# A change to a kernel

A Trainium2 kernel in Tile. Each change is traced through the code before it is run; then its result is given, and at the end why.

## The inputs

From the reference program:

~~~python
D_MODEL = 2048
BATCH = 1
SEQ = 256
DEPTH = 1
DIFF_HEADS = 8
DIFF_D = 64
NSA_HEADS = 8
NSA_KV = 2
NSA_GROUP = NSA_HEADS // NSA_KV
NSA_DK = 128
NSA_DV = 128
CMP_LEN = 32
CMP_STRIDE = 16
CMP_HIDDEN = 256
SLC_LEN = 64
SLC_TOPK = 16
WINDOW = 512
N_BUCKETS = 32
MAX_DISTANCE = 128
D_FF = 5632
CONV_W = 3
Q_BLOCK = 128
EPS = 1e-6
NEG = -1e30
FORCE = 1e30
TINY = 1e-30
DIFF_QK = DIFF_HEADS * 2 * DIFF_D
DIFF_V = DIFF_HEADS * 2 * DIFF_D
NSA_Q = NSA_HEADS * NSA_DK
NSA_K = NSA_KV * NSA_DK
NSA_V = NSA_KV * NSA_DV
N_GATES = NSA_HEADS * 3
SPLIT_SIZES = (DIFF_QK, DIFF_QK, DIFF_V, NSA_Q, NSA_K, NSA_V, NSA_K, NSA_V, NSA_K, NSA_V, N_GATES)
IN_COLS = 2 * DIFF_QK + DIFF_V + NSA_Q + 3 * (NSA_K + NSA_V) + N_GATES
MIX_WIDTH = DIFF_HEADS * 2 * DIFF_D + NSA_HEADS * NSA_DV
N_MIXERS = 2
N_A_LAYERS = (DEPTH + N_MIXERS - 1) // N_MIXERS
N_B_LAYERS = DEPTH // N_MIXERS
HGRN_EXPAND = 128
HGRN_HEADS = D_MODEL // HGRN_EXPAND
HGRN_KEY_DIM = HGRN_HEADS * HGRN_EXPAND
def setup_inputs(seed=0):
    out = dict(first_inputs(seed))
    for name, value in second_inputs(seed + 1).items():
        if name != "x":
            out[name + "_2"] = value
    return out
def setup_inputs(seed=0):
    import zlib
    import numpy as np
    out = dict(_drawn_inputs(seed))
    spreads = {}
    factors = {'lambda_q2': 51.384,
     'cmp_pos_k': 8.0,
     'conv_b': 5.499,
     'hgrn_gnorm_2': 16.437,
     'norm_pre_mix_2': 3.585,
     'norm_post_mix_2': 4.931,
     'norm_pre_ffn_2': 4.331,
     'norm_post_ffn_2': 23.139}
    for name, (base, spread) in spreads.items():
        noise = np.random.default_rng([zlib.crc32(name.encode()), seed]).standard_normal(out[name].shape)
        drawn = base * np.exp(spread * noise) if base else spread * noise
        out[name] = __import__('jax').numpy.asarray(drawn.astype(out[name].dtype))
    for name, factor in factors.items():
        out[name] = (out[name] * factor).astype(out[name].dtype)
    return out
~~~

## The kernel

This version passes the check below. Parts that the changes do not touch are left out, as marked.

~~~python
import math
from collections import deque
from contextlib import ExitStack
import numpy as np
import concourse.bass as bass
import concourse.tile as tile
from concourse import mybir
from concourse._compat import with_exitstack
F32 = mybir.dt.float32
F32R = mybir.dt.float32r
I32 = mybir.dt.int32
AF = mybir.ActivationFunctionType
ALU = mybir.AluOpType
AX = mybir.AxisListType
P = 128
T = 256
D = 2048
KB = D // P
DFF = 5632
FB = DFF // P
EPS = 1e-6
NEG = -1e30
TINY = 1e-30
LAM_INIT = 0.8 - 0.6 * math.exp(-0.3 * 0)
NCMP = 15
WAVE = 8
CH = 512
UNIT = 1024
VW = [408, 384, 384, 384]
LEVELS = [1, 2, 4, 8, 16, 32, 64]
LOAD_AHEAD = 4
SPLIT_AHEAD = 2
TICK = 4
STAG = 1
def view(t, off, dims):
    a = t if isinstance(t, bass.AP) else t[:]
    return bass.AP(tensor=a.tensor, offset=a.offset + off, ap=[list(a.ap[0])] + [list(d) for d in dims])
class Background:
    def __init__(self):
        self.tasks = deque()
        self.count = 0
    def add(self, gen):
        self.tasks.append(gen)
    def step(self):
        for _ in range(len(self.tasks)):
            g = self.tasks.popleft()
            try:
                next(g)
                self.tasks.append(g)
            except StopIteration:
                pass
    def tick(self):
        self.count += 1
        if self.count % TICK == 0:
            self.step()
    def flush(self):
        while self.tasks:
            self.step()
class Permits:
    def __init__(self, n):
        self.free = n
    def enter(self, n=1):
        while self.free < n:
            yield
        self.free -= n
    def leave(self, n=1):
        self.free += n
class Operand:
    def __init__(self, hi, lo, ready=False):
        self.hi, self.lo = hi, lo
        self.ready = set(range(FB)) if ready else set()
class Weights:
    def __init__(self, nc, units, ws, wh, wl):
        self.nc, self.units = nc, units
        self.ws, self.wh, self.wl = ws, wh, wl
        self.cur = self.loaded = self.done = 0
        self.raw, self.halves = {}, {}
    def load(self, i):
        ap, nkb, ncols = self.units[i]
        t = self.ws.tile([P, UNIT], F32, name="ws")[:, :nkb * ncols]
        for c in self.pieces(i):
            self.nc.sync.dma_start(t[:, c], ap[:, c])
        self.raw[i] = t
    def pieces(self, i):
        n = self.units[i][1] * self.units[i][2]
        m = n if i else n // 2
        return [slice(c, c + m) for c in range(0, n, m)]
    def split(self, i):
        _, nkb, ncols = self.units[i]
        n = nkb * ncols
        h = self.wh.tile([P, UNIT], F32R, name="wh")[:, :n]
        l = self.wl.tile([P, UNIT], F32R, name="wl")[:, :n]
        src = self.raw.pop(i)
        for c in self.pieces(i):
            self.nc.scalar.activation(h[:, c], src[:, c], AF.Copy)
            self.nc.vector.tensor_tensor(l[:, c], src[:, c], h[:, c], op=ALU.subtract)
        self.halves[i] = [t.rearrange("p (k c) -> p k c", k=nkb) for t in (h, l)]
    def ahead(self, i):
        while self.loaded < min(len(self.units), i + 1 + LOAD_AHEAD):
            self.load(self.loaded)
            self.loaded += 1
            if self.done < self.loaded - LOAD_AHEAD + SPLIT_AHEAD:
                self.split(self.done)
                self.done += 1
        while self.done < min(len(self.units), i + 1 + SPLIT_AHEAD):
            self.split(self.done)
            self.done += 1
    def take(self, ahead=True):
        i = self.cur
        self.cur += 1
        if ahead:
            self.ahead(i)
        return self.halves.pop(i)
@with_exitstack
def two_blocks(ctx: ExitStack, tc: tile.TileContext, a: dict, out: bass.AP, dbg=None):
    nc = tc.nc
    bg = Background()
    const = ctx.enter_context(tc.tile_pool(name="const", bufs=1))
    small = ctx.enter_context(tc.tile_pool(name="small", bufs=4))
    ws_p = ctx.enter_context(tc.tile_pool(name="ws", bufs=5))
    wh_p = ctx.enter_context(tc.tile_pool(name="wh", bufs=3))
    wl_p = ctx.enter_context(tc.tile_pool(name="wl", bufs=3))
    fr_p = ctx.enter_context(tc.tile_pool(name="fr", bufs=2))
    act_p = ctx.enter_context(tc.tile_pool(name="acts", bufs=1))
    ps_mm = ctx.enter_context(tc.tile_pool(name="ps_mm", bufs=4, space=bass.MemoryType.PSUM))
    ps_bg = ctx.enter_context(tc.tile_pool(name="ps_bg", bufs=4, space=bass.MemoryType.PSUM))
    dram = ctx.enter_context(tc.tile_pool(name="dram", bufs=1, space=bass.MemoryType.DRAM))
    ctx.enter_context(tc.manual_schedule())
    mm_use = {}
    mm_free = Permits(4)
    banks = Permits(4)
    lend = [0, False]
    def mm_ps(*cuts):
        if not mm_free.free and lend[0] and banks.free:
            t, owner = bg_ps(), banks
        else:
            while not mm_free.free:
                assert bg.tasks
                bg.step()
            t, owner = ps_mm.tile([P, 512], F32, name="mm"), mm_free
        owner.free -= 1
        if owner is banks:
            lend[0] -= 1
        views = [t[:, a:b] for a, b in cuts]
        left = [len(cuts), owner]
        for v in views:
            mm_use[id(v)] = (v, left)
        return views
    def evacuated(v):
        left = mm_use.pop(id(v))[1]
        left[0] -= 1
        if not left[0]:
            left[1].free += 1
            if left[1] is banks and lend[1]:
                lend[0] += 1
    def bg_ps():
        return ps_bg.tile([P, 512], F32, name="bg")
    units = []
    planned = {}
    def plan(name, count, n, ncols):
        at = planned.get(name, 0)
        planned[name] = at + count
        units.extend((a[name][u], n, ncols) for u in range(at, at + count))
    def plan_f(name):
        plan(name, 2, 8, P)
    def plan_v(name, width, nkb=KB):
        plan(name, nkb // 2, 2, width)
    HSEQ = []
    for h in range(KB):
        if h % 4 == 0:
            HSEQ.append(("v", h // 4))
        HSEQ += [(h, 0), (h, 1), (h, 2)]
        if h < KB - 4:
            HSEQ.append((h, 3))
    HSEQ += [(h, 3) for h in range(KB - 4, KB)]
    HSEQ = HSEQ[1:9] + HSEQ[:1] + HSEQ[9:]
    plan("win_w", KB, WAVE, P)
    plan_v("win_va", VW[0])
    plan("cw1", 16, 4, 2 * P)
    for i in range(8):
        if i in (1, 4, 5):
            plan_v("win_vb", VW[1])
        for j in range(3):
            plan_f("win_f")
    for mix_out, ffn, then in (("wout", "wup", "wdown"), ("hout", "f2in", "f2out")):
        if mix_out == "hout":
            plan("hin_w", KB, WAVE, P)
            for h, j in HSEQ[WAVE:]:
                if h == "v":
                    plan_v("hv", CH)
                else:
                    plan_f("hin")
        plan(mix_out + "_w", KB, 2, CH)
        for c in range(2):
            plan_v(mix_out, CH)
        plan(ffn + "_w", KB, WAVE, P)
        for i in range(2 * FB - WAVE):
            plan_f(ffn)
        for c in range(4):
            plan_v(then, CH, FB)
    W = Weights(nc, units, ws_p, wh_p, wl_p)
    def later(fn, *args, lag=1):
        def gen():
            for _ in range(lag):
                yield
            fn(*args)
        bg.add(gen())
    x = act_p.tile([P, 2, D], F32, name="x")
    def slot(s, name, shape=(P, KB, T), dtype=F32R):
        return act_p.tile(list(shape), dtype, name=name, tag=s)
    ident = const.tile([P, P], F32, name="ident")
    gains = const.tile([P, 4, KB], F32, name="gains")
    half = const.tile([P, 2], F32, name="half")
    nc.vector.memset(half, -0.5)
    ones = const.tile([P, P], F32, name="ones")
    nc.vector.memset(ones, 1.0)
    warm = const.tile([P, 2], F32, name="warm")
    nc.scalar.activation(warm, half, AF.Copy)
    xv = a["x"].rearrange("(t p) d -> p t d", t=2)
    first = ExitStack()
    ac = first.enter_context(tc.tile_pool(name="ac", bufs=1))
    xT = ac.tile([P, KB, T], F32, name="xT", tag="ml")
    nc.sync.dma_start(xT[:, 0:1, :], a["xT"][:, 0:1, :])
    nc.scalar.dma_start(gains, a["gains"])
    W.load(0)
    for k, n, then in ((1, 1, (1,)), (2, 2, (2, 3)), (4, 4, (4,))):
        nc.sync.dma_start(xT[:, k:k + n, :], a["xT"][:, k:k + n, :])
        for i in then:
            W.load(i)
    W.loaded = 5
    later(nc.sync.dma_start, ident, a["ident"], lag=8)
    def load_const(name, shape, dtype=F32, lag=0):
        t = const.tile(shape, dtype, name="c_" + name)
        if lag:
            later(nc.sync.dma_start, t, a[name], lag=lag)
        else:
            nc.gpsimd.dma_start(t, a[name])
        return t
    convw = load_const("convw", [P, 2 * FB, 3], lag=60)
    convb = load_const("convb", [P, 2 * FB], lag=60)
    f2conv = load_const("f2conv", [P, 2 * FB, 3], lag=60)
    lbr = load_const("lbr", [P, 2, KB], lag=17)
    lb = const.tile([P, 2, KB], F32, name="lb")
    lb1 = const.tile([P, 2, KB], F32, name="lb1")
    def lower_bounds():
        e = small.tile([P, 2, KB], F32, name="lbe", bufs=1)
        nc.vector.tensor_tensor(e, lbr, lbr, op=ALU.subtract)
        nc.scalar.activation(e, e, AF.Exp)
        s = small.tile([P, 2, KB], F32, name="lbs", bufs=1)
        nc.vector.reciprocal(s, e)
        nc.vector.tensor_mul(s, s, e)
        nc.vector.tensor_tensor(lb, s, s, op=ALU.subtract)
        nc.vector.tensor_scalar(lb1, lb, -1.0, 1.0, op0=ALU.mult, op1=ALU.add)
    G_PRE1, G_PREF1, G_PRE2, G_PREF2 = range(4)
    def need(src, k):
        while k not in src.ready:
            assert bg.tasks
            bg.step()
    def block(src):
        ps, = mm_ps((0, T))
        for k0 in range(0, KB, 8):
            h, l = W.take()
            for j in range(8):
                k = k0 + j
                need(src, k)
                nc.tensor.matmul(ps, h[:, j, :], src.hi[:, k, :], start=k == 0, stop=False)
                nc.tensor.matmul(ps, h[:, j, :], src.lo[:, k, :], start=False, stop=False)
                if j % 3 < 2:
                    bg.tick()
            for j in range(8):
                k = k0 + j
                nc.tensor.matmul(ps, l[:, j, :], src.hi[:, k, :], start=False, stop=k == KB - 1)
                if j % 4 == 3:
                    bg.tick()
        return ps
    def wave(src, before=None, after=None):
        pss = []
        for k in range(KB):
            if before:
                before(k)
            h, l = W.take()
            need(src, k)
            sh, sl = src.hi[:, k, :], src.lo[:, k, :]
            for b in range(WAVE):
                first = k == 0 and b % 2 == 0
                if first:
                    pss += mm_ps((0, T), (T, 2 * T))
                nc.tensor.matmul(pss[b], h[:, b, :], sh, start=first, stop=False, skip_group_check=True)
                nc.tensor.matmul(pss[b], h[:, b, :], sl, start=False, stop=False, skip_group_check=True)
                if b % 4 != 3:
                    bg.tick()
                if after and b in (0, 3):
                    after(k, b)
            for b in range(WAVE):
                nc.tensor.matmul(pss[b], l[:, b, :], sh, start=False, stop=k == KB - 1, skip_group_check=True)
                if b % 4 == 3:
                    bg.tick()
        lend[0] = 2
        return pss
    def rows_of(src, k, t, half):
        return (src.lo if half else src.hi)[:, k, t * P:(t + 1) * P]
    def v_unit(pss, src, k0, h, l, n, last):
        for j in range(n):
            need(src, k0 + j)
            for t, ps in enumerate(pss):
                nc.tensor.matmul(ps, rows_of(src, k0 + j, t, 0), h[:, j, :], start=k0 + j == 0, stop=False)
                nc.tensor.matmul(ps, rows_of(src, k0 + j, t, 1), h[:, j, :], start=False, stop=False)
                bg.tick()
        bg.tick()
        for j in range(n):
            for t, ps in enumerate(pss):
                nc.tensor.matmul(ps, rows_of(src, k0 + j, t, 0), l[:, j, :], start=False, stop=k0 + j == last)
            bg.tick()
        if n > 1:
            bg.tick()
    def v_chunk(src, width, nkb=KB, last=0):
        pss = [mm_ps((0, width))[0] for _ in range(2)]
        end = nkb - 2 * last
        for k in range(0, end, 2):
            v_unit(pss, src, k, *W.take(), 2, nkb - 1)
        held = [W.take(ahead=not i) for i in range(last)]
        for t, ps in enumerate(pss if last else ()):
            for k in range(end, nkb):
                need(src, k)
                h, l = (w[:, k % 2, :] for w in held[(k - end) // 2])
                nc.tensor.matmul(ps, rows_of(src, k, t, 0), h, start=False, stop=False)
                nc.tensor.matmul(ps, rows_of(src, k, t, 1), h, start=False, stop=False)
                nc.tensor.matmul(ps, rows_of(src, k, t, 0), l, start=False, stop=k == nkb - 1)
        return pss
    def wave_t(src):
        lend[0] = 1
        pss = [[mm_ps((0, CH))[0] for _ in range(2)] for _ in range(2)]
        for k in range(KB):
            h, l = W.take()
            for c in range(2):
                v_unit(pss[c], src, k, h[:, c:c + 1, :], l[:, c:c + 1, :], 1, KB - 1)
        lend[0] = 2
        return pss
    def rsqrt_of(ps2, scale, name):
        n = ps2.shape[-1]
        ms = small.tile([P, n], F32, name=name + "_ms")
        nc.vector.tensor_scalar(ms, ps2, scale, EPS, op0=ALU.mult, op1=ALU.add)
        r = small.tile([P, n], F32, name=name + "_r")
        nc.gpsimd.tensor_tensor(r, ms, half[:, :n], op=ALU.pow)
        return r
    def diagonals(r):
        dg = small.tile([P, 2, P], F32, name="dg", bufs=2)
        nc.vector.tensor_scalar(dg[:, 0, :], ident, r[:, 0:1], None, op0=ALU.mult)
        nc.scalar.activation(dg[:, 1, :], ident, AF.Copy, scale=r[:, 1:2])
        return dg
    def spread(dg):
        ps = bg_ps()[:, :T]
        nc.tensor.matmul(ps, ones, dg.rearrange("p a b -> p (a b)"), start=True, stop=True)
        return ps
    def total(ss, name):
        s2 = small.tile([P, 2], F32, name=name)
        nc.vector.tensor_reduce(s2, ss, axis=AX.X, op=ALU.add)
        return s2
    def head_norm(po, pool):
        ss = small.tile([P, 2], F32, name="hss")
        on = pool.tile([P, 2, P], F32, name="on")
        for t in range(2):
            nc.scalar.activation(on[:, t, :], po[:, t * P:(t + 1) * P], AF.Square, accum_out=ss[:, t:t + 1])
        yield
        rs = rsqrt_of(ss, 1.0 / P, "head")
        yield
        for t in range(2):
            nc.scalar.activation(on[:, t, :], po[:, t * P:(t + 1) * P], AF.Copy, scale=rs[:, t:t + 1])
        banks.leave()
        yield
        yield
        yield from banks.enter()
        pt = bg_ps()[:, :T]
        for t in range(2):
            nc.tensor.transpose(pt[:, t * P:(t + 1) * P], on[:, t, :], ident)
        yield
        return pt
    class Front:
        def __init__(self, g, h, xT=None):
            self.g, self.h, self.xT = g, h, xT
            self.ss = small.tile([P, 2, 4], F32, name="fss")
            self.R = self.r = None
        def make(self, k):
            if self.xT is not None:
                ps = self.xT[:, k, :]
            else:
                ps = bg_ps()[:, :T]
                for t in range(2):
                    nc.tensor.transpose(ps[:, t * P:(t + 1) * P], x[:, t, k * P:(k + 1) * P], ident)
            gk = gains[:, self.g, k:k + 1]
            nc.scalar.activation(self.h.hi[:, k, :], ps, AF.Copy, scale=gk)
            nc.vector.scalar_tensor_tensor(self.h.lo[:, k, :], ps, gk, self.h.hi[:, k, :],
                                           op0=ALU.mult, op1=ALU.subtract)
            self.h.ready.add(k)
        def squares(self, c):
            for t in range(2):
                sq = small.tile([P, CH], F32, name="sq", bufs=2)
                nc.scalar.activation(sq, x[:, t, c * CH:(c + 1) * CH], AF.Square, accum_out=self.ss[:, t, c:c + 1])
        def factor(self):
            self.r = rsqrt_of(total(self.ss, "fs"), 1.0 / D, "front")
            self.dg = diagonals(self.r)
        def finish(self):
            self.R = fr_p.tile([P, T], F32, name="R")
            nc.scalar.activation(self.R, spread(self.dg), AF.Copy)
    class Back:
        def __init__(self, name, yg):
            self.yg = yg
            self.gb = slot("B", "gb", (P, D), F32)
            g = a[name]
            nc.gpsimd.dma_start(self.gb, bass.AP(tensor=g.tensor, offset=g.offset, ap=[[0, P], [1, D]]))
            self.ss = small.tile([P, 2, 4], F32, name="bss")
            self.r = [None, None]
        def square(self, c, t, ps):
            sq = small.tile([P, CH], F32, name="sq", bufs=2)
            nc.scalar.activation(sq, ps, AF.Square, accum_out=self.ss[:, t, c:c + 1])
        def gain(self, c, t, ps):
            cols = slice(c * CH, (c + 1) * CH)
            nc.vector.tensor_mul(self.yg[:, t, cols], ps, self.gb[:, cols])
            evacuated(ps)
        def evac(self, c, pss):
            for t, ps in enumerate(pss):
                self.square(c, t, ps)
                self.gain(c, t, ps)
        def factor(self, t, ps):
            self.square(3, t, ps)
            s = small.tile([P, 1], F32, name="bs")
            nc.vector.tensor_reduce(s, self.ss[:, t, :], axis=AX.X, op=ALU.add)
            self.r[t] = rsqrt_of(s, 1.0 / D, "back")
            self.gain(3, t, ps)
        def residual(self, o, n, tiles=(0, 1)):
            for t in tiles:
                xs = x[:, t, o:o + n]
                nc.vector.scalar_tensor_tensor(xs, self.yg[:, t, o:o + n], self.r[t], xs,
                                               op0=ALU.mult, op1=ALU.add)
    def boundary(back, pss, g, h, xT=None):
# ... lines 436 to 444 left out
        def before(k):
            if back and k % 2 == 0 and k < KB - 2:
                back.residual((k + 2) * P, 2 * P)
            if not back and k == 2:
                nc.sync.dma_start(xT[:, 8:, :], a["xT"][:, 8:, :])
            if not back and k in (2, 5, 8, 10):
                c = slice((k // 3 if k < 10 else 3) * CH, (k // 3 if k < 10 else 3) * CH + CH)
                nc.scalar.dma_start(x[:, :, c], xv[:, :, c])
        def after(k, b):
            if b == 0:
                if k == 0:
                    fr.make(1)
                return
            if k < KB - 2:
                fr.make(k + 2)
            c = ({4: 0, 7: 1, 10: 2, 13: 3} if back else {6: 0, 9: 1, 12: 2, 14: 3}).get(k)
            if c is not None:
                fr.squares(c)
            if k == KB - 2:
                fr.factor()
# ... lines 465 to 467 left out
    def out_chunks(src, name, pool, tag):
        pss = wave_t(src)
        back = Back(name, pool.tile([P, 2, D], F32, name="yg", tag=tag))
        for c in range(2):
            later(back.evac, c, pss[c])
        later(back.evac, 2, v_chunk(src, CH))
        pss = v_chunk(src, CH, last=2)
        bg.flush()
        return back, pss
    with first:
        hhl = Operand(slot("A", "hh"), slot("B", "hl"))
        mhl = Operand(ac.tile([P, KB, T], F32R, name="mh"), None)
        V = ac.tile([P, 2, sum(VW)], F32, name="V")
        kT = ac.tile([P, 2, 2, T], F32, name="kT")
        pos = ac.tile([P, 2, 32], F32, name="pos")
        later(nc.sync.dma_start, pos, a["pos"], lag=12)
        subln = ac.tile([P, 1], F32, name="subln")
        later(nc.sync.dma_start, subln, a["subln"], lag=13)
        lq = ac.tile([64, 4], F32, name="lq")
        later(nc.sync.dma_start, lq, a["lq"], lag=14)
        cmask = ac.tile([P, 2, 2, NCMP], F32, name="cmask")
        later(nc.sync.dma_start, cmask, a["cmask"], lag=15)
        cw2 = ac.tile([P, 2, 2, P], F32, name="cw2")
        later(nc.sync.dma_start, cw2, a["cw2"], lag=16)
        kcc = ac.tile([P, 2 * NCMP], F32, name="kcc")
        vcc = ac.tile([NCMP, 2, P], F32, name="vcc")
        gate = ac.tile([P, 2, 24], F32, name="gate")
        lam = ac.tile([P, 1], F32, name="lam")
        g08 = ac.tile([P, 1], F32, name="g08")
        bias = ac.tile([P, 16, T], F32, name="bias", tag="bias")
        pcs = [ac.tile([P, 2, P], F32, name=f"pcs{i}") for i in range(2)]
# ... lines 499 to 501 left out
        cm = cp.enter_context(tc.tile_pool(name="cm", bufs=1))
        kcs = cm.tile([P, 2, 2, T], F32, name="kcs")
        bh = [cm.tile([P, 32, 2 * NCMP], F32R, name=f"bh{i}") for i in range(2)]
        bl = [cm.tile([P, 32, 2 * NCMP], F32R, name=f"bl{i}") for i in range(2)]
        relx = cm.tile([33, 16], F32, name="relx")
        nc.vector.memset(relx[32:33, :], NEG)
        later(nc.sync.dma_start, relx[0:32, :], a["relb"], lag=10)
        onehot = cm.tile([33, 384], F32, name="onehot")
        later(nc.sync.dma_start, onehot, a["onehot"], lag=11)
        def setup_small():
# ... lines 512 to 515 left out
            row = cm.tile([16, 384], F32, name="row")
            nc.vector.tensor_copy(row, ps[:16, :384])
            scr = dram.tile([16, P, 384], F32, name="scr")
# ... lines 519 to 526 left out
            prod = small.tile([64, 2], F32, name="lprod")
# ... lines 528 to 532 left out
            e = small.tile([P, 2], F32, name="lexp")
# ... lines 534 to 540 left out
        def evac(dst, ps, scale=1.0):
            nc.vector.scalar_tensor_tensor(dst, ps, scale, fr.R, op0=ALU.mult, op1=ALU.mult)
            evacuated(ps)
        def evac_cmp(i, g, ps):
            evac(kcs[:, i, g, :], ps)
        def gather_blocks(i):
            yield
            yield
            for g in range(2):
                b = cm.tile([P, 32, NCMP], F32, name="blk")
# ... lines 551 to 566 left out
        def gather_all():
            for i in range(2):
                yield from gather_blocks(i)
        bg.add(gather_all())
        have_v = set()
        def evac_v(pss, c):
            o = sum(VW[:c])
            for t in range(2):
                nc.scalar.activation(V[:, t, o:o + VW[c]], pss[t], AF.Copy, scale=fr.r[:, t:t + 1])
                evacuated(pss[t])
            if c == 0:
                nc.scalar.activation(gate, V[:, :, 0:24], AF.Exp, scale=-1.0)
                nc.vector.tensor_scalar(gate, gate, 1.0, None, op0=ALU.add)
                nc.vector.reciprocal(gate, gate)
            have_v.add(c)
        later(evac_v, v_chunk(hhl, VW[0]), 0)
        lend[0] = 0
        mhl.lo = ac.tile([P, KB, T], F32R, name="ml", tag="ml")
# ... lines 585 to 599 left out
        at = hp.enter_context(tc.tile_pool(name="at", bufs=2))
        q3 = hp.enter_context(tc.tile_pool(name="q3", bufs=3))
        state = set()
        def finish_cmp():
            yield
            hg = at.tile([2 * NCMP, 2, T], F32, name="hg", bufs=1)
# ... lines 606 to 614 left out
            hT = at.tile([P, 2, 2, n], F32, name="hT", bufs=1)
# ... lines 616 to 634 left out
        VS = {0: 24, 1: 24 + 256 + 512}
        VD = [24 + 256 + P * i for i in range(4)] + [24 + 256 + 512 + 256 + P * i for i in range(4)]
        def softmax_stats(n):
            return (small.tile([P, n], F32, name="mx"), small.tile([P, n], F32, name="ng"),
                    small.tile([P, n], F32, name="sm"), small.tile([P, n], F32, name="rc"))
        def score_max(dst, ps, b, mx):
            nc.vector.tensor_tensor_reduce(dst, ps, b, scale=1.0, scalar=NEG * 2, op0=ALU.add,
                                           op1=ALU.max, accum_out=mx)
        def inverse(rc, sm):
            nc.vector.tensor_scalar(rc, sm, TINY, None, op0=ALU.max)
            nc.vector.reciprocal(rc, rc)
        def split_out(kb, src, gain=1.0):
            hi, lo = mhl.hi[:, kb, :], mhl.lo[:, kb, :]
            nc.scalar.activation(hi, src, AF.Copy, scale=gain)
            yield
            nc.vector.scalar_tensor_tensor(lo, src, gain, hi, op0=ALU.mult, op1=ALU.subtract)
            mhl.ready.add(kb)
        heads = Permits(4)
        def nsa_head(i, q):
# ... lines 654 to 669 left out
            s_ = at.tile([P, 2, 384], F32, name="s_", bufs=3)
            c_ = at.tile([P, 2, NCMP], F32, name="ncs")
# ... lines 672 to 692 left out
            rg = small.tile([P, 3, 2], F32, name="rg")
# ... lines 694 to 706 left out
            for s in range(2):
# ... lines 708 to 712 left out
                d = at.tile([P, 512], F32, name="pT", bufs=4)
# ... lines 714 to 734 left out
        def diff_head(i, qk):
            bh = bias[:, i, :]
            yield from heads.enter()
            yield from banks.enter(2)
            pss = [bg_ps() for _ in range(2)]
            for m in range(2):
                r = slice(64 * m, 64 * m + 64)
                nc.tensor.matmul(pss[m][:, P:384], qk[r, 0, P:], qk[r, 1, :], start=True, stop=True)
                nc.tensor.matmul(pss[m][:, :P], qk[r, 0, :P], qk[r, 1, :P], start=True, stop=True)
            yield
            mx, ng, sm, rc = softmax_stats(4)
            s_ = at.tile([P, 2, 384], F32, name="s_", bufs=3)
            for m in range(2):
                score_max(s_[:, m, :P], pss[m][:, :P], bh[:, P:], mx[:, 2 * m:2 * m + 1])
                score_max(s_[:, m, P:], pss[m][:, P:384], bh, mx[:, 2 * m + 1:2 * m + 2])
            nc.vector.tensor_scalar(ng, mx, -1.0, None, op0=ALU.mult)
            banks.leave(2)
            yield
            for m in range(2):
                for t, (lo, hi) in enumerate(((0, P), (P, 384))):
                    j = 2 * m + t
                    nc.scalar.activation(s_[:, m, lo:hi], s_[:, m, lo:hi], AF.Exp, bias=ng[:, j:j + 1],
                                         accum_out=sm[:, j:j + 1])
            yield
            inverse(rc, sm)
            nc.vector.tensor_scalar(rc[:, 2:4], rc[:, 2:4], lam, -1.0, op0=ALU.mult, op1=ALU.mult)
            for t, (lo, hi) in enumerate(((0, P), (P, 384))):
                nc.vector.tensor_scalar(s_[:, 1, lo:hi], s_[:, 1, lo:hi], rc[:, 2 + t:3 + t], None, op0=ALU.mult)
                nc.vector.scalar_tensor_tensor(s_[:, 0, lo:hi], s_[:, 0, lo:hi], rc[:, t:t + 1], s_[:, 1, lo:hi],
                                               op0=ALU.mult, op1=ALU.add)
            yield
            yield
            yield from banks.enter()
            ps = bg_ps()
            for j in range(3):
                o = (0, P, T)[j]
                nc.tensor.transpose(ps[:, j * P:(j + 1) * P], s_[:, 0, o:o + P], ident)
            aT = at.tile([P, 512], F32, name="pT", bufs=4)
            nc.scalar.activation(aT[:, :384], ps[:, :384], AF.Copy)
            banks.leave()
            yield
            yield
            yield from banks.enter()
            po = bg_ps()
            v = slice(VD[i], VD[i] + P)
            nc.tensor.matmul(po[:, :P], aT[:, :P], V[:, 0, v], start=True, stop=True)
            nc.tensor.matmul(po[:, P:T], aT[:, P:T], V[:, 0, v], start=True, stop=False)
            nc.tensor.matmul(po[:, P:T], aT[:, T:384], V[:, 1, v], start=False, stop=True)
            yield
            pt = yield from head_norm(po, at)
            yield from split_out(2 * i + 1, pt, g08)
            banks.leave()
            heads.leave()
        def start_nsa(i, ps):
            q = q3.tile([P, T], F32, name="nq")
            evac(q, ps, P ** -0.5)
            bg.add(nsa_head(i, q))
        def start_diff(i, ps, qk, j):
            evac(qk[:, j, :], ps, 64 ** -0.5 if j == 0 else 1.0)
            if j == 1:
                bg.add(diff_head(i, qk))
        for i in range(8):
            if i in (1, 4, 5):
                c = {1: 1, 4: 2, 5: 3}[i]
                later(evac_v, v_chunk(hhl, VW[c]), c)
            later(start_nsa, i, block(hhl))
            qk = q3.tile([P, 2, T], F32, name="dqk")
            later(start_diff, i, block(hhl), qk, 0)
            later(start_diff, i, block(hhl), qk, 1)
        back, pss = out_chunks(mhl, "g_post1", ac, "bias")
        hp.close()
        hhl = Operand(slot("A", "hh"), slot("B", "hl"))
        fr, pss = boundary(back, pss, G_PREF1, hhl)
    def ffn(hhl, fr, pss, cw, cb, centred, post):
        with ExitStack() as ph:
            fc = ph.enter_context(tc.tile_pool(name="fc", bufs=1))
            ft = ph.enter_context(tc.tile_pool(name="ft", bufs=4))
            z0 = 1 if centred else 2
            zs = [fc.tile([P, T + 2], F32, name=f"z{i}") for i in range(3)]
            for z in zs:
                nc.vector.memset(z[:, 0:z0], 0.0)
                if centred:
                    nc.vector.memset(z[:, T + 1:], 0.0)
            ahl = Operand(fc.tile([P, FB, T], F32R, name="ah"), fc.tile([P, FB, T], F32R, name="al"))
            gated = {}
            lend[:] = 3, True
            def conv(i, ps):
                while not zs:
                    yield
                z = zs.pop()
                nc.vector.tensor_tensor(z[:, z0:z0 + T], ps, fr.R, op=ALU.mult)
                evacuated(ps)
                yield
                u = ft.tile([P, T], F32, name="u")
                if cb is not None:
                    nc.scalar.activation(u, z[:, 2:2 + T], AF.Identity, scale=cw[:, i, 2:3], bias=cb[:, i:i + 1])
                else:
                    nc.scalar.activation(u, z[:, 2:2 + T], AF.Copy, scale=cw[:, i, 2:3])
                yield
                for j in range(2):
                    nc.vector.scalar_tensor_tensor(u, z[:, j:j + T], cw[:, i, j:j + 1], u,
                                                   op0=ALU.mult, op1=ALU.add)
                zs.append(z)
                return u
            def gate_task(i, ps, lag=1):
                for _ in range(lag):
                    yield
                u = yield from conv(i, ps)
                yield
                yield
                s = ft.tile([P, T], F32, name="s", bufs=2)
                nc.scalar.activation(s, u, AF.Silu if centred else AF.Gelu_apprx_tanh)
                gated[i // 2] = s
            def up_task(i, ps, lag=1):
                for _ in range(lag):
                    yield
                u = yield from conv(i, ps)
                f = i // 2
                while f not in gated:
                    yield
                nc.vector.tensor_mul(u, gated.pop(f), u)
                yield
                yield
                nc.scalar.activation(ahl.hi[:, f, :], u, AF.Copy)
                yield
                nc.vector.tensor_tensor(ahl.lo[:, f, :], u, ahl.hi[:, f, :], op=ALU.subtract)
                ahl.ready.add(f)
            for i in range(WAVE):
                bg.add((up_task if i % 2 else gate_task)(i, pss[i], 1 + 6 * i))
            for i in range(WAVE, 2 * FB):
                bg.add((up_task if i % 2 else gate_task)(i, block(hhl)))
            back = Back(post, slot("A", "yg", (P, 2, D), F32))
            for c in range(3):
                later(back.evac, c, v_chunk(ahl, CH, FB))
            pss = v_chunk(ahl, CH, FB, last=3 if centred else 2)
            bg.flush()
            lend[:] = 0, False
        return back, pss
    back, pss = ffn(hhl, fr, pss, convw, convb, False, "g_postf1")
    with ExitStack() as ph:
        hc = ph.enter_context(tc.tile_pool(name="hc", bufs=1))
        hp = ExitStack()
        ht = hp.enter_context(tc.tile_pool(name="ht", bufs=3))
        hhl = Operand(hc.tile([P, KB, T], F32R, name="hh2", tag="hh2"), slot("B", "hl"))
        fr, pss = boundary(back, pss, G_PRE2, hhl)
        mhl = Operand(slot("A", "mh"), hc.tile([P, KB, T], F32R, name="ml2"))
        masks = hc.tile([P, len(LEVELS), P], I32, name="masks")
        nc.gpsimd.dma_start(masks, a["masks"])
        gn = hc.tile([P, 1], F32, name="gn")
        nc.gpsimd.dma_start(gn, a["gnorm"])
        heads = Permits(4)
        have_v = {}
        sigs, inputs = {}, {}
        def gate_in(h, j, ps, lag=1):
            for _ in range(lag):
                yield
            c = (0, 2, 3, 1)[j]
            if h not in sigs:
                sigs[h] = ht.tile([P, 4, T], F32, name="sig", bufs=4)
                inputs[h] = set()
            s = sigs[h][:, c, :]
            raw = ht.tile([P, T], F32, name="raw", bufs=4)
            nc.vector.tensor_tensor(raw, ps, fr.R, op=ALU.mult)
            evacuated(ps)
            yield
            nc.scalar.activation(s, raw, AF.Sigmoid)
            yield
            if c < 2:
                nc.vector.tensor_mul(s, raw, s)
            else:
                nc.scalar.activation(s, s, AF.Identity, scale=lb1[:, c - 2, h:h + 1], bias=lb[:, c - 2, h:h + 1])
            inputs[h].add(c)
            if inputs[h] >= {0, 2, 3} and c != 1:
                bg.add(recur(h))
        def recur(h):
            yield from heads.enter()
            for _ in range(STAG * (h % 3)):
                yield
            sig = sigs[h]
            q, tot = sig[:, 0, :], sig[:, 2:4, :]
            lv = ht.tile([P, 4, T], F32, name="lv")
            nc.vector.tensor_scalar(view(lv, 0, [[3 * T, 2], [1, T]]), tot, -1.0, 1.0, op0=ALU.mult, op1=ALU.add)
            ks = ht.tile([P, T], F32, name="ks")
            nc.gpsimd.tensor_add(ks, lv[:, 0, :], lv[:, 3, :])
            nc.vector.tensor_mul(lv[:, 1, :], q, tot[:, 1, :])
            nc.vector.tensor_mul(lv[:, 2, :], q, tot[:, 0, :])
            M = ht.tile([P, 2, T], F32, name="M")
            Md = view(M, 0, [[T + P, 2], [1, P]])
            yield
            kk = ht.tile([P, T], F32, name="kk")
            def keys(m):
                nc.scalar.activation(kk.rearrange("p (b s i) -> p b s i", s=2, i=m),
                                     view(lv, 0, [[2 * m, T // (2 * m)], [3 * T + m, 2], [1, m]]), AF.Copy)
            yield
            keys(1)
            yield
            yield from banks.enter()
            ps = bg_ps()
            for t in range(2):
                nc.tensor.matmul(ps[:, t * P:(t + 1) * P], ks[:, t * P:(t + 1) * P], q[:, t * P:(t + 1) * P],
                                 start=True, stop=True)
            yield
            nc.scalar.activation(Md, ps[:, :T].rearrange("p (t s) -> p t s", t=2), AF.Copy)
            banks.leave()
            yield
            for n, m in enumerate(LEVELS):
                yield from banks.enter()
                ps = bg_ps()
                nb = P // (2 * m)
                for t in range(2):
                    nc.tensor.matmul(ps[:, t * P:(t + 1) * P], kk[:, t * P:(t + 1) * P],
                                     view(lv, T + t * P, [[2 * m, nb], [T + m, 2], [1, m]]), start=True, stop=True)
                nb2 = T // (2 * m)
                nt = ht.tile([P, 2, nb2], F32, name=f"tot{m}")
                nc.vector.tensor_mul(nt, tot[:, :, 0::2], tot[:, :, 1::2])
                yield
                nc.vector.copy_predicated(Md, masks[:, n:n + 1, :].to_broadcast([P, 2, P]),
                                          ps[:, :T].rearrange("p (t s) -> p t s", t=2))
                banks.leave()
                up_v = view(lv, 0, [[2 * T + m, 2], [2 * m, 2 * nb2], [1, m]])
                tv_f = tot.rearrange("p a b -> p (a b)")
                nc.vector.tensor_tensor(up_v, up_v, view(tv_f, 1, [[-1, 2], [2, 2 * nb2], [0, m]]), op=ALU.mult)
                tot = nt
                yield
                if m < P // 2:
                    keys(2 * m)
                    yield
                    yield
            yield
            yield
            yield from banks.enter()
            ps = bg_ps()
            nc.tensor.matmul(ps[:, :P], lv[:, 0, :P], lv[:, 2, P:], start=True, stop=True)
            nc.tensor.matmul(ps[:, P:T], lv[:, 3, P:], lv[:, 1, :P], start=True, stop=True)
            yield
            nc.scalar.activation(view(M, P, [[1, T]]), ps[:, :T], AF.Copy)
            banks.leave()
            while h // 4 not in have_v:
                yield
            yield
            yield
            yield from banks.enter()
            po = bg_ps()
            vt, vo = have_v[h // 4], (h % 4) * P
            for t in range(2):
                for s in range(2):
                    nc.tensor.matmul(po[:, t * P:(t + 1) * P], M[:, s, t * P:(t + 1) * P], vt[:, s, vo:vo + P],
                                     start=s == 0, stop=s == 1)
            yield
            pt = yield from head_norm(po, ht)
            while 1 not in inputs[h]:
                yield
            u = ht.tile([P, T], F32, name="ou")
            nc.vector.scalar_tensor_tensor(u, pt, gn, sig[:, 1, :], op0=ALU.mult, op1=ALU.mult)
            banks.leave()
            yield
            nc.scalar.activation(mhl.hi[:, h, :], u, AF.Copy)
            nc.vector.tensor_tensor(mhl.lo[:, h, :], u, mhl.hi[:, h, :], op=ALU.subtract)
            mhl.ready.add(h)
            heads.leave()
        def evac_hv(pss, c):
            vt = ht.tile([P, 2, 512], F32, name="vt", bufs=2)
            for t in range(2):
                nc.scalar.activation(vt[:, t, :], pss[t], AF.Copy, scale=fr.r[:, t:t + 1])
                evacuated(pss[t])
            have_v[c] = vt
        for n, (h, j) in enumerate(HSEQ):
            if h == "v":
                later(evac_hv, v_chunk(hhl, 512), j)
            else:
                bg.add(gate_in(h, j, pss[n] if n < WAVE else block(hhl), 1 + n if n < WAVE else 1))
        lend[0] = 0
        back, pss = out_chunks(mhl, "g_post2", hc, "hh2")
        hp.close()
        hhl = Operand(slot("A", "hh"), slot("B", "hl"))
        fr, pss = boundary(back, pss, G_PREF2, hhl)
    back, pss = ffn(hhl, fr, pss, f2conv, None, True, "g_postf2")
    for t in range(2):
        back.factor(t, pss[t])
        for o in range(0, D, CH):
            back.residual(o, CH, (t,))
            nc.sync.dma_start(out[t * P:(t + 1) * P, o:o + CH], x[:, t, o:o + CH])
def _constants():
    delta = 255 - np.arange(384)
    n = np.maximum(delta, 0)
    nf = np.maximum(n, 1).astype(np.float32)
    big = 16 + (np.log(nf / np.float32(16)) / np.float32(math.log(8.0)) * np.float32(16)).astype(np.int32)
    bucket = np.where(n < 16, n, np.minimum(big, 31))
    onehot = np.zeros((33, 384), np.float32)
    onehot[np.where(delta >= 0, bucket, 32), np.arange(384)] = 1.0
    q = np.arange(T).reshape(2, P)
    seen = (16 * np.arange(NCMP) + 31)[None, None, :] <= q[:, :, None]
    cmask = np.stack([np.where(seen, 0.0, NEG), seen], 0).astype(np.float32).transpose(2, 0, 1, 3)
    i, j = np.arange(P)[:, None], np.arange(P)[None, :]
    masks = np.stack([((i // (2 * m)) == (j // (2 * m))) & ((i // m) != (j // m)) for m in LEVELS], 1)
    return {
        "onehot": onehot, "cmask": np.ascontiguousarray(cmask),
        "masks": np.ascontiguousarray(masks.astype(np.int32)), "ident": np.eye(P, dtype=np.float32),
    }
def _layout(v):
    def units(w, n, width):
        k, c = w.shape
        u = w.reshape(k // (n * P), n, P, c // width, width).transpose(3, 0, 2, 1, 4)
        return u.reshape(-1, P, n * width)
    def rows(w):
        return w.reshape(-1, P, w.shape[-1]).transpose(1, 0, 2)
    def feats(g):
        return g.reshape(-1, P).T
    o = {}
    o["x"] = v["x"][0]
    o["xT"] = rows(v["x"][0].T)
    w = v["w_in"][0]
    dq, dk, dv, nq, kc, vc, ks, vs, kw, vw, g = np.split(
        w, np.cumsum([1024, 1024, 1024, 1024, 256, 256, 256, 256, 256, 256]), axis=1)
    nw = WAVE * P
    fb = [m[:, P * i:P * i + P] for i in range(8) for m in (nq, dq, dk)]
    o["win_w"] = units(np.concatenate([kc, vc, ks, kw], 1), 1, nw)
    o["win_f"] = units(np.concatenate(fb, 1), 8, P)
    cols = np.concatenate([g, vs[:, :P], vw[:, :P], dv[:, :512], vs[:, P:], vw[:, P:], dv[:, 512:]], 1)
    o["win_va"], o["win_vb"] = units(cols[:, :VW[0]], 2, VW[0]), units(cols[:, VW[0]:], 2, VW[1])
    o["cw1"] = np.concatenate([units(v[n][0], 4, 2 * P) for n in ("cmp_k_w1", "cmp_v_w1")])
    o["cw2"] = np.stack([rows(v["cmp_k_w2"][0]), rows(v["cmp_v_w2"][0])], 1)
    o["pos"] = np.stack([v["cmp_pos_k"][0].T, v["cmp_pos_v"][0].T], 1)
    o["subln"] = v["diff_subln"][0][:, None]
    o["lq"] = np.stack([v["lambda_q1"][0], v["lambda_q2"][0], v["lambda_k1"][0], v["lambda_k2"][0]], 1)
    o["relb"] = v["rel_bias"]
    o["gains"] = np.stack([feats(v[n][0]) for n in (
        "pre_mix_norm", "pre_ffn_norm", "norm_pre_mix_2", "norm_pre_ffn_2")], 1)
    for n, name in (("g_post1", "post_mix_norm"), ("g_postf1", "post_ffn_norm"),
                    ("g_post2", "norm_post_mix_2"), ("g_postf2", "norm_post_ffn_2")):
        o[n] = v[name][0]
    wo = v["w_out"][0].reshape(2, 8, P, D)[::-1].transpose(1, 0, 2, 3).reshape(D, D)
    o["wout_w"], o["wout"] = units(wo[:, :2 * CH], 1, 2 * CH), units(wo[:, 2 * CH:], 2, CH)
    def paired(w):
        return np.stack([w[..., :DFF].reshape(-1, FB, P), w[..., DFF:].reshape(-1, FB, P)], 2)
    up = paired(v["w_up"][0]).reshape(D, 2 * DFF)
    o["wup_w"], o["wup"] = units(up[:, :nw], 1, nw), units(up[:, nw:], 8, P)
    o["convw"] = paired(v["conv_w"][0]).reshape(3, 2 * FB, P).transpose(2, 1, 0)
    o["convb"] = paired(v["conv_b"]).reshape(2 * FB, P).T
    o["wdown"] = units(v["w_down"][0], 2, CH)
    w = v["hgrn_w_in_2"][0]
    parts = [w[:, D * j:D * j + D].reshape(D, KB, P) for j in (0, 1, 2, 4)]
    seq = [(h, j) for h in range(KB) for j in range(4) if h < KB - 4 or j < 3]
    seq += [(h, 3) for h in range(KB - 4, KB)]
    hin = np.concatenate([parts[j][:, h, :] for h, j in seq], 1)
    o["hin_w"], o["hin"] = units(hin[:, :nw], 1, nw), units(hin[:, nw:], 8, P)
    o["hv"] = units(w[:, 3 * D:4 * D], 2, CH)
    wo = v["hgrn_w_out_2"][0]
    o["hout_w"], o["hout"] = units(wo[:, :2 * CH], 1, 2 * CH), units(wo[:, 2 * CH:], 2, CH)
    o["lbr"] = v["hgrn_lower_bounds_2"].reshape(2, KB, P).transpose(2, 0, 1)
    o["gnorm"] = v["hgrn_gnorm_2"][0][:, None]
    up = paired(v["ffn_w_in_2"][0]).reshape(D, 2 * DFF)
    o["f2in_w"], o["f2in"] = units(up[:, :nw], 1, nw), units(up[:, nw:], 8, P)
    o["f2conv"] = paired(v["ffn_w_conv_2"][0]).reshape(3, 2 * FB, P).transpose(2, 1, 0)
    o["f2out"] = units(v["ffn_w_out_2"][0], 2, CH)
    return {k: np.ascontiguousarray(x) for k, x in o.items()}
def kernel(**inputs):
    import concourse.bacc as bacc
    from concourse.bass_utils import run_bass_kernel_spmd
    arrays = _layout({k: np.asarray(v) for k, v in inputs.items()})
    arrays.update(_constants())
    nc = bacc.Bacc("TRN2", target_bir_lowering=False, num_devices=1)
    aps = {k: nc.dram_tensor(f"in_{k}", v.shape, mybir.dt.from_np(v.dtype), kind="ExternalInput").ap()
           for k, v in arrays.items()}
    out = nc.dram_tensor("out_0", (T, D), F32, kind="ExternalOutput").ap()
    with tile.TileContext(nc) as tc:
        two_blocks(tc, aps, out)
    r = run_bass_kernel_spmd(nc, [{f"in_{k}": v for k, v in arrays.items()}], core_ids=[0])
    return r.results[0]["out_0"].reshape(1, T, D)
~~~

## The check

Each version is built for the chip and then run in the instruction-level simulator with its race detector on. The run must end, and the outputs must be finite and agree with the reference within bounds. A version can fail by a data race, a semaphore race, a deadlock, NaN or inf, wrong values, a read of memory that it has not written, or a refusal by the build. The simulator fills memory that was never written with NaN and refuses most reads of bytes that still belong to an earlier tile. Tile gives a tile its slot at its first write; tiles of one tag take their slots in the order in which the code first writes them, while other ready work may be reordered; a deadlock over slots is found when the kernel is built. The race detector takes semaphore waits and drains, with what follows from them, as order. Queue order serves between TensorE's matmuls and transposes, except in the row-tile case below; on another engine it does not order a compute instruction's write after an earlier compute instruction's read, whatever the distance. It also counts as data races, when nothing orders them, two engines on one PSUM bank and 32-partition quadrant, reads included; two matmuls from different row tiles of one tiling mode into one bank and quadrant; and two Pool instructions in which different Q7 cores both read or both write the same 16 partitions, the cores being counted from each operand's start partition. A wait on an engine's compute instruction covers its earlier compute instructions. Most reads of SBUF or PSUM bytes last written under another tensor's name are refused, padding included.

## Change 1, to the kernel above

~~~diff
--- before.py
+++ after.py
@@ -167,12 +167,12 @@
         plan(name, nkb // 2, 2, width)
     HSEQ = []
     for h in range(KB):
-        if h % 4 == 0:
+        if h % 4 == 0 and h < KB - 4:
             HSEQ.append(("v", h // 4))
         HSEQ += [(h, 0), (h, 1), (h, 2)]
         if h < KB - 4:
             HSEQ.append((h, 3))
-    HSEQ += [(h, 3) for h in range(KB - 4, KB)]
+    HSEQ += [("v", 3)] + [(h, 3) for h in range(KB - 4, KB)]
     HSEQ = HSEQ[1:9] + HSEQ[:1] + HSEQ[9:]
     plan("win_w", KB, WAVE, P)
     plan_v("win_va", VW[0])
@@ -890,10 +890,10 @@
                 yield
             c = (0, 2, 3, 1)[j]
             if h not in sigs:
-                sigs[h] = ht.tile([P, 4, T], F32, name="sig", bufs=4)
+                sigs[h] = ht.tile([P, 4, T], F32, name="sig", bufs=5)
                 inputs[h] = set()
             s = sigs[h][:, c, :]
-            raw = ht.tile([P, T], F32, name="raw", bufs=4)
+            raw = ht.tile([P, T], F32, name="raw", bufs=3)
             nc.vector.tensor_tensor(raw, ps, fr.R, op=ALU.mult)
             evacuated(ps)
             yield
@@ -914,7 +914,7 @@
             q, tot = sig[:, 0, :], sig[:, 2:4, :]
             lv = ht.tile([P, 4, T], F32, name="lv")
             nc.vector.tensor_scalar(view(lv, 0, [[3 * T, 2], [1, T]]), tot, -1.0, 1.0, op0=ALU.mult, op1=ALU.add)
-            ks = ht.tile([P, T], F32, name="ks")
+            ks = ht.tile([P, T], F32, name="ks", bufs=2)
             nc.gpsimd.tensor_add(ks, lv[:, 0, :], lv[:, 3, :])
             nc.vector.tensor_mul(lv[:, 1, :], q, tot[:, 1, :])
             nc.vector.tensor_mul(lv[:, 2, :], q, tot[:, 0, :])
@@ -984,7 +984,7 @@
             pt = yield from head_norm(po, ht)
             while 1 not in inputs[h]:
                 yield
-            u = ht.tile([P, T], F32, name="ou")
+            u = ht.tile([P, T], F32, name="ou", bufs=2)
             nc.vector.scalar_tensor_tensor(u, pt, gn, sig[:, 1, :], op0=ALU.mult, op1=ALU.mult)
             banks.leave()
             yield
~~~

### Trace

1. Hunks in diff order.
- `HSEQ`: `("v", 3)` moves from before head 12 to after `(15, 2)`. This touches the weight plan (`hv`, `hin`), the main loop and `have_v[3]`.
- `sig`: bufs 4 to 5, [P,4,T] fp32.
- `raw`: 4 to 3.
- `ks`: pool default 3 to 2.
- `ou`: 3 to 2.

2. New sequence. After the rotation: (0,0..3), (1,0..3), v0, (2,*), (3,*), v1, heads 4 to 7, v2, heads 8 to 11, (12,0..2), (13,0..2), (14,0..2), (15,0..2), v3, (12,3), (13,3), (14,3), (15,3). Do weights still match? `plan` keeps a counter per name in `planned`. The `hin` blocks keep their relative order, equal to `seq` in `_layout`, and `hv` is still taken 0, 1, 2, 3. Plan and main loop both walk `HSEQ`, so units line up.

3. Space per partition. `sig` +4096, `raw` −1024, `ks` −1024, `ou` −1024 bytes: net +1024. The total cannot be formed, since `boundary`, `setup_small`, `finish_cmp`, `gather_blocks` and `nsa_head` are partly left out.

4. Pace of tracing. `block` ticks per unit: j%3<2 gives j = 0,1,3,4,6,7 (6), j%4==3 gives 2; 16 per block, so 4 `bg.step()` at `TICK = 4`. `v_unit` with n=2 ticks 4+1+2+1 = 8; eight units give 64 ticks, 16 steps per `v_chunk`.

5. Length of `recur`. Yields before the levels: 5, plus `STAG * (h % 3)`. Levels: six at 4 yields, the last at 2, total 26. Then 2+1 yields, so `while h // 4 not in have_v` comes about 34 steps after start, without bank waits.

6. Timeline, step 0 at the end of block (12,2). `gate_in` takes about 3 steps, so `recur(12)` starts near 3, `recur(13)` near 15+1, `recur(14)` near 27+2, `recur(15)` near 39. The v3 chunk is traced over steps 36 to 52, and `evac_hv` sets `have_v[3]` near 53. `recur(12)` reaches the wait near 37 and stays until about 53. Reading a missing `vt` is closed by that `while` line.

7. Does `heads = Permits(4)` admit head 15 meanwhile? Head 11 started near step −13 with `have_v[2]` present, and needs about 34+2 plus 12 steps, leaving near 35 to 40. At about 40 the holders are 12, 13, 14, so `recur(15)` enters well before 53.

8. Tags in `recur` on the pool default, `ht ... bufs=3`: `lv`, `M`, `kk`, `on`, `tot{m}`.
- `lv`: the last readers for head 12 are the two matmuls `lv[:, 0, :P], lv[:, 2, P:]`, traced near 36, before the `lv` of head 15 near 39. Closed narrowly.
- `kk`: last read at level 64, earlier still.
- `M`: first written by `nc.scalar.activation(Md, ps[:, :T]..., AF.Copy)`, five yields in, near step 44 for head 15. Its last reader is `matmul(po..., M[:, s, ...], vt[:, s, ...])`, after the `have_v` wait.

9. Are four `M` tiles live at step 44? Heads 12, 13 and 14 each wrote theirs (near 8, 21, 34). None reaches the `po` matmul before about 55. The write for head 15 needs a fourth slot, and none frees until `po` of head 12 runs.

10. Can that matmul run first? It reads `vt`, written by `evac_hv` with `nc.scalar.activation(vt[:, t, :], pss[t], ...)`, on the same engine as the blocked `Md` copy and traced about nine steps later under `tc.manual_schedule()`. The Trainium skill, "PSUM — Partial Sum Buffer", states that the ScalarE queue is strict FIFO. If other ready work is moved past the blocked copy, a second path remains: the remaining v3 units need `W.split`, and level matmuls of head 15 take `bg` tiles, first written in code order. The level-1 bank of head 15 is freed only by `copy_predicated(Md, ...)`, which needs `M`. Levels 1, 2 and later each hold one bank (steps about 45, 49, 53), plus the blocked `ks·q` bank: four of `ps_bg bufs=4` are held by about 53 to 55, when `po = bg_ps()` of head 12 is traced. The cycle closes there too, narrowly.

11. The old order: v3 finished before (12,0), so head 12 read `M` about 37 steps after starting, near 40, ahead of the write by head 15 near 44. The move removes that margin.

12. Remaining tags.
- `sig` with 5: head 15 reuses the slot of head 10, finished earlier.
- `raw` lives three steps; lags `1 + n` give three overlapping at most, blocks one per four steps.
- `ks` is read four yields after its write, with heads 12 or more steps apart; heads 0 and 1 fit in two slots.
- `ou` lives one step; heads 12 to 15 are spaced by their (h,3) blocks, four steps.
- `vt` with 2: v3 takes the slot of v1, whose readers, heads 4 to 7, are long done.

13. Weighing. The extra 1 KiB could be refused for space, which is only possible. The `M` shortage follows from trace order, with about nine steps of margin on the queue path. A deadlock over slots, found at build, is expected first.

Verdict before the run: it deadlocks (chance of passing: 22 in 100).

### Result

The version deadlocked.

~~~text
DeadlockException: Deadlock detected!
Tile M_18369 (needed by I-18427, InstActivation from kernel.py::937) is waiting for a slot of tag 'M' (without tag= or offset=, a tile's tag is its name) of pool 'ht' (bufs=3); all of that tag's slots are held by M_17570, M_17865, M_18166.
Tile ws_18528 (needed by I-18529, InstDMACopy from kernel.py::82) is waiting for a slot of tag 'ws' (without tag= or offset=, a tile's tag is its name) of pool 'ws' (bufs=5); all of that tag's slots are held by ws_18376, ws_18410, ws_18438, ws_18471, ws_18497.
If the tiles on a line above must be live at the same time, raise bufs= for their tag or give some of them another tag.
  line 1100, in kernel: with tile.TileContext(nc) as tc:
~~~

## Trying a fix

Step 9 found it: `M_18369` is head 15's, and `M_17570`, `M_17865` and `M_18166` belong to heads 12 to 14, head 12 waiting for `have_v[3]`. The full `ws` line follows. `heads = Permits(4)` admits four holders, so `M` needs four slots; `tot{m}` can pay for it.

~~~diff
--- before.py
+++ after.py
@@ -919,5 +919,5 @@
             nc.vector.tensor_mul(lv[:, 1, :], q, tot[:, 1, :])
             nc.vector.tensor_mul(lv[:, 2, :], q, tot[:, 0, :])
-            M = ht.tile([P, 2, T], F32, name="M")
+            M = ht.tile([P, 2, T], F32, name="M", bufs=4)
             Md = view(M, 0, [[T + P, 2], [1, P]])
             yield
@@ -946,5 +946,5 @@
                                      view(lv, T + t * P, [[2 * m, nb], [T + m, 2], [1, m]]), start=True, stop=True)
                 nb2 = T // (2 * m)
-                nt = ht.tile([P, 2, nb2], F32, name=f"tot{m}")
+                nt = ht.tile([P, 2, nb2], F32, name=f"tot{m}", bufs=2)
                 nc.vector.tensor_mul(nt, tot[:, :, 0::2], tot[:, :, 1::2])
                 yield
~~~

Four `M` slots match the four permits, so head 15 never waits for head 12's `M` slot. The slot costs 2048 bytes per partition; one slot fewer of every `tot{m}` returns 2048 with padding, leaving the change's net 1024, whose fit remains unproven. Each `tot{m}` lasts about five steps, while heads two apart are 24 or more apart, so two slots should serve. The later burst of heads 12 and 13 needs two `on` tiles and staggered `ou` tiles, which fit. Chance of passing: 77 in 100.

The patched version passed the check.

The run confirms that four `M` slots remove the deadlock and that the space fits; the patched version was not run on a chip. The patch cures the fault and keeps the whole change, giving up one slot of each `tot{m}`, a cut that no run tested alone. "24 or more apart" is false: `STAG * (h % 3)` starts heads 13 and 15 23 steps apart. `lv`, `kk` and `on` still have three slots for four permits.

## Why change 1 failed

A tile's first write waits while all slots of its tag are held, as the deadlock message states, so what a task holds across `while h // 4 not in have_v` must be counted against `heads = Permits(4)`. Before the change, timing protected three slots: head 12 read `M` 36 yields after starting, while head 15 started 36 steps later and wrote four or more yields after that.

On a chip. The build stops while the instructions are being ordered, so no program exists and nothing reaches a chip.

The trace in hindsight. The verdict before the run was right. Steps 9 and 10 decided it.

- Step 8, "five yields in": the `Md` copy follows four yields, so steps 8, 9 and 11 put each `M` write one step too far from the start of its head.
- Step 6, "`gate_in` takes about 3 steps": it adds `recur` in the fourth step after its block, and `recur` first runs in the fifth. The starts are therefore two steps early, and the `M` writes fall near 9, 22, 35 and 45, with `evac_hv` near 54.
- Step 12, "`ks` is read four yields after its write, with heads 12 or more steps apart": it is three yields, and `STAG * (h % 3)` starts heads 14 and 15 ten steps apart. That still leaves two slots enough.
- Step 12, "heads 12 to 15 are spaced by their (h,3) blocks, four steps": head 12 is held by `evac_hv` and not by its block, so by the same count its `ou` comes only about two steps before that of head 13. Each lasts one step, so two slots still serve.
- Step 7, "plus 12 steps": nine yields follow the `have_v` wait (2+1+5+1).

The `ws` line fits the ScalarE path. The `ps_bg` path of step 10 is unconfirmed, because the message lists no `bg` tile. Step 3's space doubt is settled by the patched version: its net growth is the same 1024 bytes, and it passed. It also keeps the changed counts for `sig`, `raw`, `ks` and `ou`, which therefore pass together with the move, though none was tested alone.

To carry over. When a producer such as a value chunk moves later in the issue sequence, list the tiles that tasks hold while they wait for it. Compare each tag's `bufs` with the number of tasks that the permits admit before the producer's instructions are traced.
